# A change to a kernel

A Trainium2 kernel in raw Bass. Each change is traced through the code before it is run; then its result is given, and at the end why.

## The inputs

From the reference program:

~~~python
D_MODEL = 1024
BATCH = 1
SEQ = 512
DEPTH = 1
CTX_LEN = 256
GRID_W = 64
EPS = 1e-6
N_ATTN_HEADS = 8
ATTN_DH = 64
ATTN_DV = 2 * ATTN_DH
ATTN_QK_DIM = N_ATTN_HEADS * 2 * ATTN_DH
ATTN_V_DIM = N_ATTN_HEADS * ATTN_DV
ATTN_SCALE = ATTN_DH ** -0.5
ATTN_QBLOCK = 128
ROPE_THETA = 10000.0
ROPE_AXIS_DIM = ATTN_DH // 2
D_SSD = D_MODEL
SSD_HEADDIM = 64
SSD_HEADS = D_SSD // SSD_HEADDIM
SSD_GROUPS = 4
SSD_HPG = SSD_HEADS // SSD_GROUPS
SSD_STATE = 128
SSD_CONV_W = 3
SSD_CHUNK = 64
XBC_DIM = D_SSD + 2 * SSD_GROUPS * SSD_STATE
IN_SPLITS = (ATTN_QK_DIM, 2 * ATTN_QK_DIM, 2 * ATTN_QK_DIM + ATTN_V_DIM, 2 * ATTN_QK_DIM + ATTN_V_DIM + D_SSD, 2 * ATTN_QK_DIM + ATTN_V_DIM + D_SSD + XBC_DIM, 2 * ATTN_QK_DIM + ATTN_V_DIM + D_SSD + XBC_DIM + 2 * SSD_HEADS)
IN_COLS = IN_SPLITS[-1] + 2 * D_MODEL
N_EXPERTS = 64
EXPERT_FF = 256
SHARED_FF = 256
TOP_K = 8
N_EXPERT_GROUPS = 8
TOPK_GROUPS = 4
ROUTED_SCALE = 2.5
MOE_BLOCK = 128
DEPTH_2 = 2
HEAD_DIM = 64
def setup_inputs(seed=0):
    out = dict(first_inputs(seed))
    for name, value in second_inputs(seed + 1).items():
        if name != "x":
            out[name + "_2"] = value
    return out
def setup_inputs(seed=0):
    import zlib
    import numpy as np
    out = dict(_drawn_inputs(seed))
    spreads = {}
    factors = {'lam_k2': 2.92, 'd_skip': 2.817, 'conv_b_2': 4.95}
    for name, (base, spread) in spreads.items():
        noise = np.random.default_rng([zlib.crc32(name.encode()), seed]).standard_normal(out[name].shape)
        drawn = base * np.exp(spread * noise) if base else spread * noise
        out[name] = jnp.asarray(drawn.astype(out[name].dtype))
    for name, factor in factors.items():
        out[name] = (out[name] * factor).astype(out[name].dtype)
    return out
~~~

## The kernel

This version passes the check below. Parts that the changes do not touch are left out, as marked.

~~~python
import itertools
import numpy as np
import concourse.bass as bass
from concourse import mybir
from contextlib import ExitStack
F32 = mybir.dt.float32
ACT = mybir.ActivationFunctionType
ALU = mybir.AluOpType
AX = mybir.AxisListType.X
P = 128
D = 1024
KD = D // P
SEQ = 512
NT = SEQ // P
CTX = 256
NC = CTX // P
EPS = 1e-6
GW = 512
# ... lines 19 to 24 stand in the diff
    def __call__(self, eng, ins):
        self.n += 1
        ins.then_inc(self.sem, 1)
        eng.wait_ge(self.sem, self.n)
class Ring:
    def __init__(self, buf, landed, used):
        self.buf, self.landed, self.used = buf, landed, used
        self.sent, self.taken, self.owed = 0, 0, False
        self.filled = [0] * SLOTS
    def slot(self, n):
        return self.buf[:, n % SLOTS]
class Chip:
    def __init__(self, nc, ctx, t):
        self.nc, self.ctx, self.t = nc, ctx, t
        self.uid = 0
# ... lines 40 to 45 stand in the diff
        self.vlink = Link(self.sem("vector_step"))
        self.alink = Link(self.sem("scalar_step"))
        self.glink = Link(self.sem("pool_step"))
# ... lines 49 to 61 stand in the diff
        self.placed[id(tensor)] = (tensor, name, start, shape)
        return tensor
    def rounded(self, tensor):
        _, name, start, shape = self.placed[id(tensor)]
        self.uid += 1
        return self.nc.alloc_sbuf_tensor_at(f"{name}_r_{self.uid}", shape, F32R, offset=start)
    def over(self, tensor, name, shape, dt, skip=0):
        _, _, start, _ = self.placed[id(tensor)]
        self.uid += 1
        tensor = self.nc.alloc_sbuf_tensor_at(f"{name}_o_{self.uid}", shape, dt, offset=start + 4 * skip)
        self.placed[id(tensor)] = (tensor, name, start + 4 * skip, shape)
        return tensor
    def sem(self, name):
        self.uid += 1
        s = self.nc.alloc_semaphore(f"{name}_{self.uid}")
        self.sems.append(s)
        return s
    def lasting(self, name):
        self.uid += 1
        return self.nc.alloc_semaphore(f"{name}_{self.uid}")
# ... lines 82 to 114 left out
class SplitRing:
    def __init__(self, c):
        flat = c.ring.buf[:].rearrange("p s n -> p (s n)")
        self.raw = [flat[:, i * PART:(i + 1) * PART] for i in range(RAW_SLOTS)]
        self.landed = [c.sem(f"raw_landed{i}") for i in range(RAW_SLOTS)]
        self.high_ready, self.low_ready, self.used = c.sem("high_ready"), c.sem("low_ready"), c.sem("split_used")
        self.sizes, self.fill, self.filled = [], [], [0] * RAW_SLOTS
        self.highs = self.lows = self.taken = 0
        self.owed = self.debt = 0
        self.early = 0
        self.borrowed = {}
        self.kept, self.settled, self.lent = None, False, None
        self.high_made = self.low_made = False
# ... lines 128 to 141 left out
    def ahead(self, sp, tiles, pairs=()):
        first = len(self.sizes)
# ... lines 144 to 199 left out
        high, low = self.pair(n)
# ... lines 201 to 236 left out
class Begun:
    def __init__(self, h, pairs):
        self.h, self.pairs, self.slots = h, pairs, []
# ... lines 240 to 247 left out
class Opened:
    def __init__(self, h):
        self.h = h
# ... lines 251 to 301 left out
KA = A_W // P
# ... lines 303 to 305 left out
KF = FF // P
FT = 256
def dilated_attention(c, triples, pair, tiles):
    nc = c.nc
    J = len(triples)
    with ExitStack() as s:
        room = c.over(c.hT, "joint_room", [P, KD * SEQ], F32)
# ... lines 313 to 416 left out
def project_heads(c, jobs, src, ahead=None, given=None, spare=(), scratch=None, pool_work=None, beside=None, tables=None, late=None, first=None, begun=None, opened=None):
# ... lines 418 to 423 left out
    with ExitStack() as s:
# ... lines 425 to 522 left out
        def _(dve):
# ... lines 524 to 541 left out
            for i, (job, w) in enumerate(works):
# ... lines 543 to 552 left out
                if pending is not None:
                    finish(*pending)
                    pending = None
                if w["rope"]:
                    pending = r, i
                    r += 1
# ... lines 559 to 567 stand in the diff
        c.nc.scalar.activation(junk, c.x[:, t], ACT.Square, scale=1.0 / 32, accum_out=self.mean[:, t:t + 1]).then_inc(self.squared, 1)
    def root(self, c, pool, t):
        at = slice(t, t + 1)
        pool.wait_ge(self.squared, t + 1)
        c.nc.gpsimd.tensor_scalar(self.mean[:, at], self.mean[:, at], EPS, None, ALU.add).then_inc(self.lifted, 1)
        pool.wait_ge(self.lifted, t + 1)
        c.nc.gpsimd.tensor_tensor(self.rs[:, at], self.mean[:, at], c.half[:, 0:1], ALU.pow).then_inc(self.rooted, 1)
class Turn:
    def __init__(self, c, row, xg, rs, rooted, banks, high, low):
        self.row, self.xg, self.rs, self.rooted, self.banks, self.high, self.low = row, xg, rs, rooted, banks, high, low
        self.weighted, self.turned = c.sem("turn_weighted"), c.sem("turn_turned")
        self.highs, self.lows = c.sem("turn_high"), c.sem("turn_low")
    def weigh(self, c, dve, t):
# ... lines 581 to 584 left out
        c.nc.vector.scalar_tensor_tensor(self.xg[:, t % 2], c.x[:, t], self.rs[:, t:t + 1], self.row, ALU.mult, ALU.mult).then_inc(self.weighted, 1)
# ... lines 586 to 603 left out
class Residual:
    def __init__(self, c, s, gain, ft):
        self.gain, self.ft = gain, ft
        self.mean = c.sb(s, "branch_mean", [P, NT])
        self.rs = c.sb(s, "branch_rstd", [P, NT])
        self.done, self.squared, self.lifted = c.sem("res_done"), c.sem("res_squared"), c.sem("res_lifted")
        self.rooted, self.fed, self.added = c.sem("res_rooted"), c.sem("res_fed"), c.sem("res_added")
    def both(self, c, t):
        return c.ps[:, 2 * t:2 * t + 2]
    def square(self, c, act, t, rows):
# ... lines 614 to 619 left out
        c.nc.scalar.activation(self.ft[:, t % 2].rearrange("p (b n) -> p b n", b=2), self.both(c, t), ACT.Square, scale=1.0 / 32,
                               accum_out=self.mean[:, t:t + 1]).then_inc(self.squared, 1)
    def root(self, c, pool, t):
        at = slice(t, t + 1)
        pool.wait_ge(self.squared, t + 1)
        c.nc.gpsimd.tensor_scalar(self.mean[:, at], self.mean[:, at], EPS, None, ALU.add).then_inc(self.lifted, 1)
        pool.wait_ge(self.lifted, t + 1)
        c.nc.gpsimd.tensor_tensor(self.rs[:, at], self.mean[:, at], c.half[:, 0:1], ALU.pow).then_inc(self.rooted, 1)
# ... lines 628 to 634 left out
class Tail:
    def __init__(self, c, res, rows, turn):
        self.c, self.res, self.rows, self.turn = c, res, rows, turn
# ... lines 638 to 693 left out
class TailBegun(Tail):
    def __init__(self, c, res, rows, turn, begun):
        super().__init__(c, res, rows, turn)
        self.begun = begun
# ... lines 698 to 751 left out
class TurnPlain(Turn):
    def weigh(self, c, dve, t):
# ... lines 754 to 756 left out
        c.nc.vector.tensor_scalar(self.xg[:, t % 2], c.x[:, t], self.rs[:, t:t + 1], None, ALU.mult).then_inc(self.weighted, 1)
# ... lines 758 to 807 left out
        high, low = weights[hf]
# ... lines 809 to 818 left out
def project_norm(c, w, groups, lhs, gain, scratch, rows_of, ahead, begun, rows_late=None):
# ... lines 820 to 860 left out
DOWN = [(0, 4), (4, 2), (6, 4), (10, 4), (14, 4), (18, 4)]
def ffn(c, l, big, src, gain, next_rows, ahead, early, store, opened, following):
    nc, t = c.nc, c.t
    w_up, w_down = t["w_up_2"][l], t["w_down_2"][l]
    with ExitStack() as s:
# ... lines 866 to 893 left out
        own, first, second = (own_high, own_low), (src[0][:, 0:4], src[0][:, 4:8]), (src[1][:, 0:4], src[1][:, 4:8])
# ... lines 895 to 946 left out
        def _(act):
            def lhs_part(i):
# ... lines 949 to 952 left out
                first, n = DOWN[i]
                act.wait_ge(multd, min(KF, first + n))
                nc.scalar.activation(parts_of(i)[0], gT[:, first:first + n], ACT.Copy).then_inc(lhs_high, 1)
            c.split.high(c, act)
            for f in range(KF + 1):
# ... lines 958 to 961 left out
                if f < KF:
                    for v in range(2):
# ... lines 964 to 966 left out
                        ch = v * KF + f
                        nc.scalar.activation(a[:, f % 2, v], c.ps[:, 2 * (f % 4) + v], ACT.Identity, scale=conv[:, 2, ch:ch + 1],
                                             bias=bias[:, ch:ch + 1]).then_inc(begun, 1)
# ... lines 970 to 995 left out
        def _(dve):
            def lhs_part(i):
                dve.wait_ge(lhs_high, i + 1)
                first, n = DOWN[i]
                high, low = parts_of(i)
                nc.vector.tensor_tensor(low, gT[:, first:first + n], high.bitcast(F32), ALU.subtract).then_inc(lhs_low, 1)
            c.split.low(c, dve)
            for f in range(KF + 1):
                if f >= ready:
                    c.split.low(c, dve)
                if f < KF:
                    for v in range(2):
                        ch = v * KF + f
# ... lines 1009 to 1011 left out
                    for v in range(2):
                        ch = v * KF + f
# ... lines 1014 to 1034 left out
class TurnBeside:
    AFTER = (3, 5, 6, 7)
    BEFORE = {0: ((0, 1), ()), 4: ((2,), (0,)), 6: ((3,), (1,)), 7: ((), (2,))}
    def __init__(self, c, turn):
        self.c, self.turn = c, turn
# ... lines 1040 to 1058 left out
class ForgetBeside:
    def __init__(self, c, s, fx, t, lf):
        self.c, self.fx, self.t, self.lf = c, fx, t, lf
        self.bf = c.sb(s, "forget_bias", [P, B_HEADS])
        self.by_head = c.sb(s, "forget_by_head", [B_HEADS, SEQ])
        self.turned = c.sem("forget_turned")
        self.landed = c.sem("fox_landed")
        self.ready, self.summed, self.parted = c.sem("forget_ready"), c.sem("forget_summed"), c.sem("forget_parted")
# ... lines 1067 to 1118 left out
class FoxRoom:
    def __init__(self, c, big, rows, qT, kT, vp):
        self.qT, self.kT, self.vp = qT, kT, vp
        W = KD * SEQ
        self.pT = [big[:, i * 2 * SEQ:(i + 1) * 2 * SEQ].rearrange("p (s b n) -> p s b n", s=2, b=NT) for i in range(2)]
        self.qp = [c.over(big, "q_parts_even", [P, 2, SEQ], F32R, 2 * W), c.over(big, "q_parts_odd", [P, 2, SEQ], F32R, W)]
        self.kp = [c.over(big, "k_parts_even", [P, 2, SEQ], F32R, 2 * W + 2 * SEQ), None]
        self.pr = [c.over(big, f"probs{i}", [P, 2, SEQ], F32, at * SEQ) for i, at in enumerate((10, 12, 14, 20))]
        self.pick, self.pick_r = c.over(c.gate, "minus_head_plain", [P, B_HEADS, P], F32), c.over(c.gate, "minus_head", [P, B_HEADS, P], F32R)
        self.cT = c.over(rows, "cumulated_parts", [P, SEQ], F32R)
        self.ident_r = c.over(rows, "ident_rounded", [P, P], F32R, SEQ)
        self.causal_r = c.over(rows, "causal_rounded", [P, P], F32R, SEQ + P)
        z_e = c.over(rows, "forget_terms", [P, 2, NT, B_HEADS], F32, SEQ + 2 * P)
        self.z, self.e = z_e[:, 0], z_e[:, 1]
        self.chigh = c.over(rows, "cumulated_high", [3 * B_HEADS, SEQ], F32R, D)
        self.tri = c.over(rows, "triangles", [P, 3, P], F32, D + SEQ)
        self.prepared = c.sem("fox_prepared")
# ... lines 1136 to 1138 left out
    def prepare(self, c, pool, f):
        qp, kp, done = self.qp[f % 2], self.kp[f % 2], self.prepared
# ... lines 1141 to 1143 left out
        c.nc.gpsimd.tensor_copy(qp[:, 0], self.qT[:, f]).then_inc(done, 1)
        pool.wait_ge(done, 4 * f + 2)
        c.nc.gpsimd.tensor_tensor(kp[:, 1], self.kT[:, f], kp[:, 0].bitcast(F32), ALU.subtract).then_inc(done, 1)
        c.nc.gpsimd.tensor_tensor(qp[:, 1], self.qT[:, f], qp[:, 0].bitcast(F32), ALU.subtract).then_inc(done, 1)
# ... lines 1148 to 1152 left out
def fox(c, t, room):
# ... lines 1154 to 1156 left out
    pT, qp, kp, pr, vp = room.pT, room.qp, room.kp, room.pr, room.vp
# ... lines 1158 to 1160 left out
    with ExitStack() as s:
# ... lines 1162 to 1183 left out
        def _(pe):
            for n in range(U + 3):
                if n < U:
                    f, i = divmod(n, NT)
                    W = (i + 1) * P
                    if i == 0:
                        pe.wait_ge(room.prepared, 4 * (f + 1))
# ... lines 1191 to 1270 left out
def block2(c, out, y_dram, acc):
# ... lines 1272 to 1279 left out
    with ExitStack() as s2:
        kept = [c.over(acc, f"weight_part{i}", [P, PART], F32R, i * PART) for i in range(2)]
        kept += [c.sb(s2, f"weight_part{i}", [P, PART], F32R) for i in range(2, 4)]
        c.split.kept = kept if c.split.highs % 2 else kept[2:4] + kept[0:2]
        rows = c.sb(s2, "norm_rows", [P, 2, D])
# ... lines 1285 to 1294 stand in the diff
        def permuted(x, tile, z):
            return x[:, 4 * z:4 * z + 4].rearrange("p k (c u) -> p k c u", c=4)[:, :, :, 32 * tile:32 * tile + 32]
        class Dilated(Turn):
# ... lines 1298 to 1304 stand in the diff
                         [[(KD, FT, cols(t["w_qkv_a_2"][0], n * FT, FT))] for n in range(RAW_SLOTS)], rows[:, 1])
        with ExitStack() as s:
            plain = c.sb(s, "oT_parts", [P, 2, KA, SEQ])
            rounded = c.rounded(plain)
# ... lines 1309 to 1311 left out
            with ExitStack() as sa:
                qT = c.sb(sa, "qT", [P, KA, SEQ])
# ... lines 1314 to 1363 left out
        with ExitStack() as s:
# ... lines 1365 to 1375 left out
            with ExitStack() as sa:
                qT = c.sb(sa, "qT", [P, KD, SEQ])
# ... lines 1378 to 1396 left out
                room = FoxRoom(c, big, rows, qT, kT, vp)
# ... lines 1398 to 1444 left out
    half = rd // 2
# ... lines 1446 to 1474 left out
SSD_H, SSD_G, SSD_P = 16, 4, 64
TC = NC + NT
class EarlyExperts:
    def __init__(self, c):
        first, second = (c.ring.buf[:, i] for i in range(2))
        self.router = first[:, 0:KD * EXPERTS].rearrange("p (k n) -> p k n", n=EXPERTS)
        self.down = first[:, KD * EXPERTS:KD * EXPERTS + 2 * D].rearrange("p (k n) -> p k n", k=2)
        self.up = second.rearrange("p (v k n) -> p v k n", v=2, k=KD)
        self.router_in, self.up_in, self.down_in = (c.lasting(f"early_{n}") for n in ("router", "up", "down"))
# ... lines 1484 to 1489 left out
def block1_mixer(c, early):
    nc, t = c.nc, c.t
    w_in = t["w_in"][0]
    with ExitStack() as s1:
        hcT = c.sb(s1, "hc_high", [P, KD, CTX], F32R)
        low = c.sb(s1, "h_low", [P, KD, SEQ])
        lowc = c.sb(s1, "hc_low", [P, KD, CTX])
        lam = c.sb(s1, "minus_lambda", [P, 1])
# ... lines 1498 to 1510 stand in the diff
        hc_flat = [a[:].rearrange("p k n -> p (k n)") for a in hc]
        o_parts = (c.rounded(oT), c.rounded(o_low))
        opened = diff_attention(c, w_in, h, hc, lam, o_low, o_parts, subln, hc_flat)
        c.clear_sems()
        merge(c, w_in, h, yT, o_parts, cond, early, opened)
COND, ADA_B, PRE_MIX, PRE_FFN, SSD_GAIN, TAPS, CONV_B, SUBLN = 0, 16, 64, 72, 80, 88, 136, 152
COLUMNS = 153
def front(c, h, hc, low, lowc, lam, cond, subln, ssd_gain, yT, xt, btok, bT, cT, taps, bias, loads, conv_first):
    nc, t = c.nc, c.t
    flat = lambda a: a[:].rearrange("p a b -> p (a b)")
    with ExitStack() as s:
        slots = [c.ring.buf[:, 0], c.ring.buf[:, 1], flat(yT), flat(xt)[:, 0:KD * GW]]
        slots = [x.rearrange("p (k n) -> p k n", n=GW) for x in slots]
        ctx_tok = flat(xt)[:, KD * GW:KD * GW + NC * D].rearrange("p (t d) -> p t d", d=D)
        room = flat(btok)
# ... lines 1526 to 1535 left out
        ss = spare[:, 1640:1640 + TC]
        rs = spare[:, 1648:1648 + TC]
# ... lines 1538 to 1560 left out
        def _(sp):
# ... lines 1562 to 1570 left out
            sp.dma_start(ctx_tok, t["ctx"][0].rearrange("(t p) d -> p t d", p=P)).then_inc(ctx_in, 16)
# ... lines 1572 to 1623 left out
        def _(act):
            def square(i):
                if i:
                    act.wait_ge(summed, i)
                nc.scalar.activation(sq, src[i], ACT.Square, scale=1.0 / 32, accum_out=ss[:, i:i + 1]).then_inc(summed, 1)
# ... lines 1629 to 1631 left out
            def high(k):
                m = mcol[k // 4][:, :, k % 4]
                nc.scalar.activation(h[0][:, k], low[:, k], ACT.Identity, scale=m[:, 0, 0:1], bias=m[:, 1, 0:1]).then_inc(highs, 1)
                nc.scalar.activation(hc[0][:, k], lowc[:, k], ACT.Identity, scale=m[:, 0, 1:2], bias=m[:, 1, 1:2]).then_inc(highs, 1)
            act.wait_ge(columns_in, 16)
            nc.scalar.activation(cond[:], columns[:, COND:COND + 16].rearrange("p (k w) -> p k w", w=2), ACT.Silu).then_inc(silud, 1)
# ... lines 1638 to 1647 left out
            act.wait_ge(taken_v, TC)
            act.wait_ge(taken_a, TC)
# ... lines 1650 to 1659 left out
        def _(pool):
            for n, (a, z) in enumerate(((0, 2), (2, NT), (NT, TC))):
                pool.wait_ge(summed, z)
                nc.gpsimd.tensor_scalar(ss[:, a:z], ss[:, a:z], EPS, None, ALU.add).then_inc(lifted, 1)
                pool.wait_ge(lifted, n + 1)
                pool.wait_ge(halved, 1)
                nc.gpsimd.tensor_tensor(rs[:, a:z], ss[:, a:z], c.half[:, 0:z - a], ALU.pow).then_inc(rooted, 1)
        @block.vector
        def _(dve):
            L = lambda ins: c.vlink(dve, ins)
            def scale(i):
# ... lines 1671 to 1673 left out
                nc.vector.tensor_scalar(xs[:, i % 2], src[i], rs[:, i:i + 1], None, ALU.mult).then_inc(scaled, 1)
# ... lines 1675 to 1695 left out
            def parts(k):
# ... lines 1697 to 1700 left out
                nc.vector.tensor_scalar(tmpc[:, k % 2], lowc[:, k], m[:, 0, 1:2], m[:, 1, 1:2], ALU.mult, ALU.add).then_inc(tmps, 1)
# ... lines 1702 to 1706 left out
                nc.vector.tensor_tensor(hc[1][:, k], tmpc[:, k % 2], hc[0][:, k].bitcast(F32), ALU.subtract).then_inc(lows, 1)
# ... lines 1708 to 1734 left out
            dve.wait_ge(taken_v, TC)
            dve.wait_ge(taken_a, TC)
# ... lines 1737 to 1749 left out
            dve.wait_ge(ready, 4)
            for k in range(4, KD):
                parts(k)
# ... lines 1753 to 1759 stand in the diff
    bT = c.sb(s0, "B_T", [P, SSD_G, CTX + SEQ])
    cT = c.sb(s0, "C_T", [P, SSD_G, SEQ])
    dt = c.sb(s0, "dt", [P, TC, 2 * SSD_H])
    da = c.sb(s0, "dt_a", [P, TC, 2 * SSD_H])
# ... lines 1764 to 1770 stand in the diff
        btok = c.sb(s, "B_tokens", [P, TC, SSD_G * P])
        with ExitStack() as b:
            taps = c.sb(b, "taps", [P, 3, 16])
            bias = c.sb(b, "conv_bias", [P, 16])
            arow = c.sb(b, "a_row", [P, 2 * SSD_H])
            dbias = c.sb(b, "dt_bias", [P, 2 * SSD_H])
            spare = c.rounded(hs[1])
            c.split.kept = [spare[:, n] for n in range(NT)]
            def loads(sp, landed):
                sp.dma_start(arow[:], t["a_log"].rearrange("a d h -> a (d h)").to_broadcast([P, 2 * SSD_H])).then_inc(landed, 16)
                sp.dma_start(dbias[:], t["dt_bias"].rearrange("a d h -> a (d h)").to_broadcast([P, 2 * SSD_H])).then_inc(landed, 16)
                sp.dma_start(tri[:], t["tri"].rearrange("a p n -> p a n")).then_inc(landed, 16)
                sp.dma_start(drow[:], t["d_skip"].to_broadcast([P, SSD_H])).then_inc(landed, 16)
                return 4
            first(btok, bT, cT, taps, bias, loads, conv_tiles(w_in))
            conv_project(c, w_in, h, hc, xt, bT, cT, btok, taps, bias, yT[:].rearrange("p k n -> p (k n)"))
            with ExitStack() as bb:
# ... lines 1788 to 1820 left out
                def _(act):
                    c.split.high(c, act)
                    nc.scalar.activation(arow[:], arow[:], ACT.Exp).then_inc(step, 1)
                    for n, (bank, a, z) in enumerate(((3, 0, CTX), (4, CTX, CTX + SEQ))):
                        act.wait_ge(across, n + 1)
                        nc.scalar.activation(raw[:, a:z], c.ps[0:2 * SSD_H, bank, 0:z - a], ACT.Copy).then_inc(rawed, 1)
# ... lines 1827 to 1834 left out
                def _(dve):
# ... lines 1836 to 1844 left out
                    nc.vector.tensor_tensor(da[:], dt[:], arow[:].unsqueeze(1).to_broadcast([P, TC, 32]), ALU.mult).then_inc(step, 1)
# ... lines 1846 to 1848 left out
        xd = c.over(btok, "x_dt", [P, 3, 2, GP], F32, 3 * 2 * HG * P + P + 2 * GP + SSD_G * NT)
        heads4 = lambda a: a.rearrange("p (h q) -> p h q", q=SSD_P)
        spread = c.sem("so_spread")
        def rows_of(i):
            tile, g = units[i]
            return xt[:, tile + NC, g * GP:(g + 1) * GP]
        def spread_spin(spin, i):
            tile, g = units[i]
            for d, m in ((0, LE), (1, GE)):
                nc.gpsimd.tensor_tensor(spin[:, d], tri[:, m:m + 1].to_broadcast([P, HG, P]),
                                        da[:, tile + NC, 16 * d + HG * g:16 * d + HG * (g + 1)].unsqueeze(2).to_broadcast([P, HG, P]), ALU.mult)
        def spread_x(xd, i):
            tile, g = units[i]
            for d in range(2):
                last = nc.gpsimd.tensor_tensor(heads4(xd[:, d]), heads4(rows_of(i)),
# ... lines 1864 to 1871 stand in the diff
            kept = c.sem("st_kept")
            block = b.enter_context(nc.Block())
            x_parts, gate_parts, xt_parts = c.rounded(c.x), c.rounded(c.gate), c.over(xt, "xt_part", [P, PART], F32R)
            lent = [x_parts[:].rearrange("p t d -> p (t d)")[:, i * PART:(i + 1) * PART] for i in range(2)]
# ... lines 1876 to 1878 left out
            for n in range(5):
                plan.append((0, n, max(n - 1, 0), max(n - 2, 0) if n else None))
                plan.append((1, (1, 0, 5, 4, 3)[n], (3, 3, 2, 1, 0)[n], (None, 3, 3, 2, 1)[n]))
            @block.sync
            def _(sp):
# ... lines 1884 to 1890 stand in the diff
                for i in range(1, len(plan), 2):
                    if i >= 2:
                        act.wait_ge(outer, i - 1)
                    to, rows, weights = weighs(i)
                    for hd in range(SSD_H):
# ... lines 1896 to 1901 left out
            def _(pool):
                pool.wait_ge(wt_ready, 2)
                for i in range(0, len(plan), 2):
# ... lines 1905 to 1909 left out
                    nc.gpsimd.tensor_tensor(to.rearrange("p (h q) -> p h q", q=SSD_P), rows.rearrange("p (h q) -> p h q", q=SSD_P),
                                            weights.unsqueeze(2).to_broadcast([P, SSD_H, SSD_P]), ALU.mult).then_inc(weighted[0], 1)
# ... lines 1912 to 1914 left out
            def _(pe):
                for i, (d, ch, _, _) in enumerate(plan):
# ... lines 1917 to 1921 left out
                    for g in range(SSD_G):
                        last = nc.tensor.matmul(c.ps[:, 2 * (i % 2) + g // 2, (g % 2) * GP:(g % 2 + 1) * GP],
                                                btok[:, ch, g * P:(g + 1) * P], xw[:, i % 2, g * GP:(g + 1) * GP], start=True, stop=True)
                    last.then_inc(outer, 1)
                warm(c, 7, 14)
# ... lines 1927 to 1934 stand in the diff
                    new = hs[d][:, to]
                    psum = c.ps[:, 2 * (i % 2):2 * (i % 2) + 2].rearrange("p b n -> p (b n)")
                    if frm is None:
                        dve.wait_ge(outer, i + 1)
                        nc.vector.tensor_copy(new, psum).then_inc(kept, 1)
                    else:
                        L(nc.vector.tensor_tensor(new.rearrange("p (h q) -> p h q", q=SSD_P), hs[d][:, frm].rearrange("p (h q) -> p h q", q=SSD_P),
                                                  ex[:, ch, 64 + 16 * d:80 + 16 * d].unsqueeze(2).to_broadcast([P, SSD_H, SSD_P]), ALU.mult))
                        dve.wait_ge(outer, i + 1)
                        nc.vector.tensor_tensor(new, new, psum, ALU.add).then_inc(kept, 1)
# ... lines 1945 to 1955 stand in the diff
        cb = [cb_own[:].unsqueeze(1), tri[:, ONES:ONES + 1]]
        c.split.buffers(c, s)
        done = c.sem("so_products")
# ... lines 1959 to 1968 left out
        block = s.enter_context(nc.Block())
# ... lines 1970 to 1974 left out
        def _(pool):
            def root(j):
                at = slice(j, j + 1)
                pool.wait_ge(squared, j + 1)
                nc.gpsimd.tensor_scalar(rs[:, at], rs[:, at], EPS, None, ALU.add).then_inc(lifted, 1)
                pool.wait_ge(lifted, j + 1)
                nc.gpsimd.tensor_tensor(rs[:, at], rs[:, at], c.half[:, 0:1], ALU.pow).then_inc(rooted, 1)
# ... lines 1982 to 2028 left out
        def _(act):
            def square(j):
# ... lines 2031 to 2033 left out
                nc.scalar.activation(sq, rows_of(j), ACT.Square, scale=1.0 / 16, accum_out=rs[:, j:j + 1]).then_inc(squared, 1)
            c.split.high(c, act)
            for i in range(U):
# ... lines 2037 to 2044 left out
                nc.scalar.activation(sz[i % 2], c.ps[:, b + 1, 0:GP], ACT.Silu).then_inc(silud, 1)
# ... lines 2046 to 2048 left out
        def _(dve):
# ... lines 2050 to 2054 left out
            for i in range(U + 1):
# ... lines 2056 to 2064 left out
                if i:
                    j = i - 1
                    tile, g = units[j]
                    ch = tile + NC
# ... lines 2069 to 2077 left out
                    nc.vector.tensor_tensor(rows_of(j), skip, c.ps[:, 4 * (j % 2), GP:2 * GP], ALU.add).then_inc(ready, 1)
# ... lines 2079 to 2092 left out
def z_tiles(w_in):
    GP = D // SSD_G
# ... lines 2095 to 2099 left out
def conv_project(c, w_in, h, hc, xt, bT, cT, btok, taps, bias, scratch):
    nc = c.nc
    N = 16
    ALL = CTX + SEQ
# ... lines 2104 to 2189 left out
                    dve.wait_ge(turned, j + 1)
                    nc.vector.tensor_copy(tokens(j, 0, 4), c.ps[:, 4 + 2 * (j % 2)].rearrange("p (t n) -> p t n", n=P)).then_inc(taken_v, 1)
def diff_attention(c, w_in, h, hc, lam, o_low, o_parts, gcol, hc_flat):
# ... lines 2193 to 2199 stand in the diff
            rope = c.sb(sa, "rope", [P, 2, SEQ])
            rot = c.sb(sa, "rotation", [P, P])
            rot_r = c.rounded(rot)
# ... lines 2203 to 2206 left out
            opened = [Opened(h) for _ in range(2)]
            for hh in range(2):
                with ExitStack() as sh:
                    qT = c.sb(sh, "qT", [P, 4, SEQ])
                    kT = c.sb(sh, "kT", [P, 4, ALL])
                    v = c.sb(sh, "v", [P, TC, GW])
                    parts = list(zip(h, hc))
                    turns = (rope[:, 0], rope[:, 1], rot_r[:])
                    kl = c.rounded(kT)
                    xr = c.rounded(c.x)[:].rearrange("p t d -> p (t d)")
                    kh = xr[:, 0:4 * ALL].rearrange("p (h n) -> p h n", n=ALL)
                    qp = xr[:, 4 * ALL:4 * D].rearrange("p (i x n) -> p i x n", i=4, x=2)
                    def part_keys(pool, roped, left):
                        parted = c.sem("keys_parted")
                        for f in range(4):
                            pool.wait_ge(roped, 5 + f)
                            pool.wait_ge(left, f + 1)
                            nc.gpsimd.tensor_copy(kh[:, f], kT[:, f]).then_inc(parted, 1)
# ... lines 2225 to 2236 left out
                    for n in range(2):
                        jobs.append(([(KD, FT2, cols(w_in, Q0 + hh * GW + n * FT2, FT2))], [work(qT[:, f], turns, f, False, 64 ** -0.5) for f in (2 * n, 2 * n + 1)]))
                    for n in range(2):
                        jobs.append(([(KD, FT2, cols(w_in, K0 + hh * GW + n * FT2, FT2))],
                                     [work(kT[:, f, CTX:], turns, f, False) for f in (2 * n, 2 * n + 1)] +
                                     [work(kT[:, f, 0:CTX], None, f, True) for f in (2 * n, 2 * n + 1)]))
                    for n in range(2):
                        jobs.append(([(KD, FT2, cols(w_in, V0 + hh * GW + n * FT2, FT2))], [token_work(tile, n) for tile in range(TC)]))
                    if hh == 0:
                        c.split.lend(second)
                    project_heads(c, jobs, None, given=parts, scratch=[x.rearrange("p i d -> p (i d)").rearrange("p (i n) -> p i n", n=GW) for x in (c.gate[:], c.rounded(c.gate)[:])],
                                  pool_work=part_keys, tables=(tables, landed, 32, rot_r[:], rot[:]) if hh == 0 else None, opened=opened[0] if hh else None)
                    if hh == 0:
                        following = [[(KD, FT2, cols(w_in, c0 + GW + n * FT2, FT2))] for c0 in (Q0, K0) for n in range(2)]
                        c.split.lend(second)
# ... lines 2252 to 2260 stand in the diff
    U = len(units)
    halves_of = slice(0, 64), slice(64, P)
    with ExitStack() as s:
        pr = c.sb(s, "probs", [P, 3, 2, ALL])
        prT = scratch[:, 0:2 * ALL].rearrange("p (i t n) -> p i t n", i=2, t=TC)
        sq = scratch[:, 2 * ALL:2 * ALL + P]
        ob = scratch[:, 2 * ALL + P:2 * ALL + 4 * P].rearrange("p (i n) -> p i n", n=P)
        o_high, o_low_r = o_parts
        mx = c.sb(s, "minus_maxima", [P, 2, 2])
# ... lines 2270 to 2275 stand in the diff
        maxed = c.sem("du_maxed")
        expd = c.sem("du_exp")
        mixed = c.sem("du_mixed")
# ... lines 2279 to 2286 left out
        block = s.enter_context(nc.Block())
# ... lines 2288 to 2298 left out
        def _(pool):
            def root(j):
# ... lines 2301 to 2303 left out
                nc.gpsimd.tensor_scalar(ss[:, at], ss[:, at], EPS, None, ALU.add).then_inc(lifted, 1)
                pool.wait_ge(lifted, j + 1)
                nc.gpsimd.tensor_tensor(ss[:, at], ss[:, at], c.half[:, 0:1], ALU.pow).then_inc(rooted, 1)
            def low(j):
                pool.wait_ge(out_high, j + 1)
                nc.gpsimd.tensor_tensor(place(o_low_r, j), place(o_low, j), place(o_high, j).bitcast(F32), ALU.subtract).then_inc(out_low, 1)
            def parts(i):
# ... lines 2311 to 2320 left out
                nc.gpsimd.tensor_copy(qp[:, i % 4, 0], qT[:, h, tok]).then_inc(parted, 1)
                pool.wait_ge(parted, 2 * i + 1)
                nc.gpsimd.tensor_tensor(qp[:, i % 4, 1], qT[:, h, tok], qp[:, i % 4, 0].bitcast(F32), ALU.subtract).then_inc(parted, 1)
# ... lines 2324 to 2390 left out
        def _(act):
            def take_out(m):
                act.wait_ge(out_turned, m + 1)
                nc.scalar.activation(place(o_low, m), c.ps[:, 7, 3 * P:4 * P], ACT.Copy, scale=gcol[:]).then_inc(out_full, 1)
            def high_out(m):
                act.wait_ge(out_full, m + 1)
                nc.scalar.activation(place(o_high, m), place(o_low, m), ACT.Copy).then_inc(out_high, 1)
            for i in range(1, U + 6):
# ... lines 2399 to 2422 left out
                if 0 <= j < U:
                    act.wait_ge(boxed, j + 1)
                    nc.scalar.activation(sq, ob[:, j % 3], ACT.Square, scale=P ** -0.5, accum_out=ss[:, j:j + 1]).then_inc(squared, 1)
# ... lines 2426 to 2430 left out
        def _(dve):
            L = lambda ins: c.vlink(dve, ins)
            for i in range(1, U + 5):
                e, k, m = i - 1, i - 2, i - 5
                if m >= 0:
                    dve.wait_ge(rooted, m + 1)
                    nc.vector.tensor_scalar(ob[:, m % 3], ob[:, m % 3], ss[:, m:m + 1], None, ALU.mult).then_inc(scaled, 1)
# ... lines 2438 to 2451 left out
def merge_tiles(c):
    t = c.t
    w_in, w_attn, w_ssd = t["w_in"][0], t["w_branch_attn"][0], t["w_branch_ssd"][0]
    return [[(KD, P, cols(src, c0 + i * P, P)) for src, c0 in kind] for i in range(KD)
            for kind in (((w_in, G0), (w_in, G0 + D)), ((w_attn, 0), (w_ssd, 0)))]
def merge(c, w_in, h, yT, o_parts, cond, early, opened):
    nc, t = c.nc, c.t
    with ExitStack() as s:
        mT = c.sb(s, "mergedT", [P, KD, SEQ])
        x_back = c.sem("x_back")
        with ExitStack() as b:
# ... lines 2463 to 2470 left out
            rs = c.sb(b, "rstd", [P, NT])
# ... lines 2472 to 2512 left out
            def _(pe):
# ... lines 2514 to 2523 left out
                for i in range(KD):
                    b0 = 4 * (i % 2)
                    for pair in range(2):
                        first = i == 0 and pair == 0
# ... lines 2528 to 2561 left out
            def _(act):
# ... lines 2563 to 2578 left out
                for n, at in enumerate(pieces):
                    if n == 2:
                        act.wait_ge(left, KD)
                    nc.scalar.activation(o_parts[0][:, at], mT[:, at], ACT.Copy).then_inc(m_high, 1)
# ... lines 2583 to 2586 left out
            def _(dve):
                L = lambda ins: c.vlink(dve, ins)
                def m_part(n):
                    at = pieces[n]
                    dve.wait_ge(m_high, n + 1)
                    nc.vector.tensor_tensor(o_parts[1][:, at], mT[:, at], o_parts[0][:, at].bitcast(F32), ALU.subtract).then_inc(m_low, 1)
                def step(j):
# ... lines 2594 to 2596 left out
                    if k == 0:
                        if q >= 2:
                            dve.wait_ge(collected, q - 1)
                        nc.vector.tensor_scalar(acc[q % 2], w, cond[:, k, 0:1], None, ALU.mult).then_inc(stepped, 1)
                    else:
                        dve.wait_ge(stepped, j)
                        nc.vector.scalar_tensor_tensor(acc[q % 2], w, cond[:, k, 0:1], acc[q % 2], ALU.mult, ALU.add).then_inc(stepped, 1)
                def finish(q):
# ... lines 2605 to 2611 left out
                    elif q == 2:
                        nc.vector.tensor_tensor(c.shift2[:], c.ps[:, bank, 0:KD], c.shift2[:], ALU.add).then_inc(finished, 1)
                    else:
                        nc.vector.tensor_tensor(c.scale2[:], c.ps[:, bank, 0:KD], c.scale2[:], ALU.add).then_inc(finished, 1)
# ... lines 2616 to 2674 left out
def experts(c, s, h_dram, table, y_dram, acc, early):
# ... lines 2676 to 2687 left out
    def carve(shape, dt=F32, parts=P, at=None):
# ... lines 2689 to 2707 left out
    sg, sel, mask, key, wt, dest = (carve([NT, E]) for _ in range(6))
# ... lines 2709 to 3343 left out
def combine_norm(c, y_dram, acc, turn, rows, load_row, ahead, room):
    nc = c.nc
    HALF = TOP_K // 2
    with ExitStack() as s:
        got = c.sb(s, "expert_rows", [P, 4, HALF, D])
        junk = c.sb(s, "squares", [P, D])
        mean = c.sb(s, "ffn_mean", [P, NT])
        rs = c.sb(s, "ffn_rstd", [P, NT])
# ... lines 3352 to 3407 left out
        def _(act):
            def square(t):
# ... lines 3410 to 3412 left out
                nc.scalar.activation(junk[:], acc[:, t], ACT.Square, scale=1.0 / 32, accum_out=mean[:, t:t + 1]).then_inc(squared, 1)
# ... lines 3414 to 3432 left out
        def _(pool):
            def root(t):
                at = slice(t, t + 1)
                pool.wait_ge(squared, t + 1)
                nc.gpsimd.tensor_scalar(mean[:, at], mean[:, at], EPS, None, ALU.add).then_inc(lifted, 1)
                pool.wait_ge(lifted, t + 1)
                nc.gpsimd.tensor_tensor(rs[:, at], mean[:, at], c.half[:, 0:1], ALU.pow).then_inc(rooted, 1)
# ... lines 3440 to 3531 left out
~~~

## The check

Each version is built for the chip and then run in the instruction-level simulator with its race detector on. The run must end, and the outputs must be finite and agree with the reference within bounds. A version can fail by a data race, a semaphore race, a deadlock, NaN or inf, wrong values, a read of memory that it has not written, or a refusal by the build. The simulator fills memory that was never written with NaN and refuses most reads of bytes that still belong to an earlier tile. The race detector takes semaphore waits and drains, with what follows from them, as order. Queue order serves between TensorE's matmuls and transposes, except in the row-tile case below; on another engine it does not order a compute instruction's write after an earlier compute instruction's read, whatever the distance. It also counts as data races, when nothing orders them, two engines on one PSUM bank and 32-partition quadrant, reads included; two matmuls from different row tiles of one tiling mode into one bank and quadrant; and two Pool instructions in which different Q7 cores both read or both write the same 16 partitions, the cores being counted from each operand's start partition. A wait on an engine's compute instruction covers its earlier compute instructions. Most reads of SBUF or PSUM bytes last written under another tensor's name are refused, padding included.

## Change 1, to the kernel above

~~~diff
--- before.py
+++ after.py
@@ -19,6 +19,7 @@
 SLOTS = 2
 F32R = mybir.dt.float32r
 RAW_SLOTS, PART = 4, 2048
+LINE = 256
 class Link:
     def __init__(self, sem):
         self.sem, self.n = sem, 0
@@ -40,6 +41,10 @@
         self.sems = []
         self.placed = {}
         self.ps = ctx.enter_context(nc.psum_tensor("banks", [P, 8, GW], F32))
+        self.shift2 = self.sb(ctx, "shift2", [P, KD])
+        self.scale2 = self.sb(ctx, "scale2", [P, KD])
+        self.half = self.sb(ctx, "minus_half", [P, 8])
+        self.pre_ffn = self.sb(ctx, "pre_ffn", [P, KD])
         self.x = self.sb(ctx, "x_tok", [P, NT, D])
         self.hT = self.sb(ctx, "hT", [P, KD, SEQ])
         self.ident = self.sb(ctx, "ident", [P, P])
@@ -49,13 +54,16 @@
         self.ring = Ring(self.sb(ctx, "weights", [P, SLOTS, KD * GW]),
                          [self.sem(f"weights_landed{i}") for i in range(SLOTS)], self.sem("weights_used"))
         self.gate = self.sb(ctx, "gate_rows", [P, 2, D])
-        self.shift2 = self.sb(ctx, "shift2", [P, KD])
-        self.scale2 = self.sb(ctx, "scale2", [P, KD])
         self.split = SplitRing(self)
-        self.half = self.sb(ctx, "minus_half", [P, 8])
-        self.pre_ffn = self.sb(ctx, "pre_ffn", [P, KD])
         self.sems = []
-    def sb(self, ctx, name, shape, dt=F32):
+    def line_up(self, ctx):
+        gap = -((self.nc.sbuf_base + 31) // 32 * 32) % LINE
+        if gap:
+            self.uid += 1
+            ctx.enter_context(self.nc.sbuf_tensor(f"gap_{self.uid}", [P, gap // 4], F32))
+    def sb(self, ctx, name, shape, dt=F32, lined=True):
+        if lined and shape[0] == P and int(np.prod(shape[1:])) >= 2 * P:
+            self.line_up(ctx)
         self.uid += 1
         start = (self.nc.sbuf_base + 31) // 32 * 32
         tensor = ctx.enter_context(self.nc.sbuf_tensor(f"{name}_{self.uid}", shape, dt))
@@ -559,9 +567,9 @@
             if pending is not None:
                 finish(*pending)
 class Rows:
-    def __init__(self, c, s, rs):
+    def __init__(self, c, s, rs, mean=None):
         self.rs = rs
-        self.mean = c.sb(s, "mean_square", [P, NT])
+        self.mean = c.sb(s, "mean_square", [P, NT]) if mean is None else mean
         self.squared, self.lifted = c.sem("rows_squared"), c.sem("rows_lifted")
         self.rooted = c.sem("rows_rooted")
     def square(self, c, act, t, junk):
@@ -1285,10 +1293,10 @@
         hl = c.sb(s2, "h_low", [P, KD, SEQ], F32R)
         hh = c.rounded(c.hT)
         h = (hh, hl)
-        rs = c.sb(s2, "rstd", [P, NT])
+        rs, mean = c.shift2[:, 0:NT], c.scale2[:, 0:NT]
         rows_back = c.sem("rows_back")
         def plain_turn(b, row_ap, xg):
-            squares = Rows(c, b, rs)
+            squares = Rows(c, b, rs, mean)
             return squares, Turn(c, row_ap, xg, rs, squares.rooted, own_banks,
                                  lambda tile, z: hh[:, 4 * z:4 * z + 4, tile * P:(tile + 1) * P],
                                  lambda tile, z: hl[:, 4 * z:4 * z + 4, tile * P:(tile + 1) * P])
@@ -1298,7 +1306,7 @@
             def half(self, c, tile, z):
                 return c.ps[:, self.banks(tile, z)].rearrange("p (k u c) -> p k c u", k=4, c=4)
         with ExitStack() as s:
-            squares = Rows(c, s, rs)
+            squares = Rows(c, s, rs, mean)
             turn = Dilated(c, rows[:, 0], c.sb(s, "x_gained", [P, 2, D]), rs, squares.rooted, lambda tile, z: 4 + 2 * (tile % 2) + z,
                            lambda tile, z: permuted(hh, tile, z), lambda tile, z: permuted(hl, tile, z))
             combine_norm(c, y_dram, acc, turn, squares, lambda sp, landed: row(sp, rows[:, 0], gains[0, 0:1], landed),
@@ -1498,13 +1506,14 @@
         cond = c.sb(s1, "conditions", [P, KD, 2])
         subln = c.sb(s1, "subln_gain", [P, 1])
         ssd_gain = c.sb(s1, "ssd_gain", [P, KD])
+        drow = c.sb(s1, "d_skip", [P, SSD_H])
         h = (c.rounded(c.hT), c.rounded(low))
         hc = (hcT, c.rounded(lowc))
         yT = c.sb(s1, "yT", [P, KD, SEQ])
         with ExitStack() as s:
             xt = c.sb(s, "x_ssd", [P, TC, D])
             with ExitStack() as st:
-                ssd(c, st, w_in, h, hc, xt, yT, lambda *room: front(c, h, hc, low, lowc, lam, cond, subln, ssd_gain, yT, xt, *room))
+                ssd(c, st, w_in, h, hc, xt, yT, drow, lambda *room: front(c, h, hc, low, lowc, lam, cond, subln, ssd_gain, yT, xt, *room))
             plain_transpose(c, lambda tile: xt[:, NC + tile], NT, KD, lambda k, tile: yT[:, k, tile * P:(tile + 1) * P], lambda k: ssd_gain[:, k:k + 1],
                             ahead=[[(KD, FT2, cols(w_in, c0 + n * FT2, FT2))] for c0 in (Q0, K0) for n in range(2)])
         oT, o_low = c.sb(s1, "oT", [P, KD, SEQ]), c.sb(s1, "oT_low", [P, KD, SEQ])
@@ -1753,7 +1762,7 @@
             dve.wait_ge(lamd, 3)
             L(nc.vector.tensor_tensor(lam[:], le[:, 1:2], le[:, 0:1], ALU.subtract))
             nc.vector.tensor_scalar(lam[:], lam[:], -LAM_INIT, None, ALU.add)
-def ssd(c, s0, w_in, h, hc, xt, yT, first):
+def ssd(c, s0, w_in, h, hc, xt, yT, drow, first):
     nc, t = c.nc, c.t
     HG = SSD_H // SSD_G
     GP = HG * SSD_P
@@ -1764,7 +1773,6 @@
     tri = c.sb(s0, "triangles", [P, 5, P])
     LE, GT, GE, LT, ONES = range(5)
     ex = c.sb(s0, "decays", [P, TC, 6 * SSD_H])
-    drow = c.sb(s0, "d_skip", [P, SSD_H])
     hs = [yT[:].rearrange("p k n -> p (k n)").rearrange("p (t d) -> p t d", d=D),
           c.sb(s0, "states_backward", [P, NT, D])]
     with ExitStack() as s:
@@ -1864,8 +1872,9 @@
                                                dt[:, tile + NC, 16 * d + HG * g:16 * d + HG * (g + 1)].unsqueeze(2).to_broadcast([P, HG, SSD_P]), ALU.mult)
             last.then_inc(spread, 1)
         with ExitStack() as b:
-            wt = c.sb(b, "end_weights", [P, TC, 2 * SSD_H])
-            xw = c.sb(b, "x_weighted", [P, 2, D])
+            wt = [ex[:, :, n:n + 16] for n in (16, 48)]
+            c.sb(b, "room_below", [P, 184])
+            xw = c.sb(b, "x_weighted", [P, 2, D], lined=False)
             weighted = [c.sem(f"st_weighted{i}") for i in range(2)]
             outer = c.sem("st_outer")
             wt_ready = c.sem("st_weights")
@@ -1884,7 +1893,7 @@
                 c.split.ahead(sp, z_tiles(w_in))
             def weighs(i):
                 d, ch, _, _ = plan[i]
-                return xw[:, i % 2], xt[:, ch], wt[:, ch, 16 * d:16 * d + 16]
+                return xw[:, i % 2], xt[:, ch], wt[d][:, ch]
             @block.scalar
             def _(act):
                 act.wait_ge(wt_ready, 2)
@@ -1927,8 +1936,8 @@
             @block.vector
             def _(dve):
                 L = lambda ins: c.vlink(dve, ins)
-                nc.vector.tensor_tensor(wt[:, :, 0:16], dt[:, :, 0:16], ex[:, :, 16:32], ALU.mult).then_inc(wt_ready, 1)
-                nc.vector.tensor_tensor(wt[:, :, 16:32], dt[:, :, 16:32], ex[:, :, 48:64], ALU.mult).then_inc(wt_ready, 1)
+                for d in range(2):
+                    nc.vector.tensor_tensor(wt[d], dt[:, :, 16 * d:16 * d + 16], wt[d], ALU.mult).then_inc(wt_ready, 1)
                 for i, (d, ch, to, frm) in enumerate(plan):
                     if i >= 2:
                         dve.wait_ge(kept, i - 1)
@@ -1945,11 +1954,11 @@
                     if i == 3:
                         c.split.low_ahead(c, dve)
     with ExitStack() as s:
-        kept_rooms = [c.sb(s, "dt_a_masked_room", [P, 3, 2, HG, P])]
+        kept_rooms = [c.sb(s, "dt_a_masked_room", [P, 3, 2, HG, P], lined=False)]
         cb_own = c.sb(s, "masked_CB", [P, P])
-        off = c.sb(s, "from_states", [P, 2 * GP])
+        off = c.sb(s, "from_states", [P, 2 * GP], lined=False)
         rs = c.sb(s, "z_rstd", [P, SSD_G * NT])
-        kept_rooms.append(c.sb(s, "x_dt_room", [P, 3, 2, GP]))
+        kept_rooms.append(c.sb(s, "x_dt_room", [P, 3, 2, GP], lined=False))
         assert [c.placed[id(a)][2] for a in kept_rooms] == [c.placed[id(a)][2] for a in (spin, xd)]
         lent = [bT[:, i, 0:CTX] for i in range(SSD_G)]
         sz, sq, skip = lent[0:2], lent[2], lent[3]
@@ -2193,7 +2202,6 @@
     nc, t = c.nc, c.t
     ALL = CTX + SEQ
     with ExitStack() as s:
-        ss = c.sb(s, "sum_squares", [P, 2, 4 * NT])
         second = [a[:, 4:8].rearrange("p k n -> p (k n)") for a in o_parts]
         scratch = c.gate[:].rearrange("p i d -> p (i d)")
         with ExitStack() as sa:
@@ -2252,9 +2260,9 @@
                     else:
                         following = merge_tiles(c)
                         c.split.lend(hc_flat)
-                    diff_units(c, hh, qT, qp, kh, kl, v, o_low, o_parts, ss[:, hh], lam, gcol, scratch, following, opened[hh])
+                    diff_units(c, hh, qT, qp, kh, kl, v, o_low, o_parts, lam, gcol, scratch, following, opened[hh])
     return opened[1]
-def diff_units(c, hh, qT, qp, kh, kl, v, o_low, o_parts, ss, lam, gcol, scratch, following, opened):
+def diff_units(c, hh, qT, qp, kh, kl, v, o_low, o_parts, lam, gcol, scratch, following, opened):
     nc = c.nc
     ALL = CTX + SEQ
     units = [(tile, h) for tile in range(NT) for h in range(4)]
@@ -2270,6 +2278,7 @@
         ls = c.sb(s, "sums", [P, 3, 2])
         rl = c.sb(s, "one_over_sums", [P, 4, 2])
         ratio = c.sb(s, "ratios", [P, 2])
+        ss = c.sb(s, "sum_squares", [P, 4 * NT])
         parted = c.sem("du_q_parted")
         scored = c.sem("du_scored")
         closed = c.sem("du_shared_bank_closed")
~~~

### Trace

1. Hunks in order.
- `LINE = 256` is a new constant.
- `Chip.__init__`: `shift2`, `scale2`, `half` and `pre_ffn` move from the end to the front of SBUF. `line_up` inserts a gap tensor before large [P, ...] tensors, and `sb` gains `lined`.
- `Rows` takes an optional `mean`.
- `block2`: `rs` and `mean` become `c.shift2[:, 0:NT]` and `c.scale2[:, 0:NT]`, shared by both users of `Rows`.
- `block1_mixer`: `drow` is allocated in `s1` and passed to `ssd`, which drops its own.
- State phase of `ssd`: `wt` becomes views of `ex` columns 16:32 and 48:64; a filler of 184 words precedes `xw`, which is not lined; `weighs` indexes `wt[d][:, ch]`; the vector products are in place.
- Product phase: `lined=False` on three tensors, with the placement assert kept.
- `diff_attention`: `ss` moves into `diff_units` as [P, 16].

2. `line_up`. `gap = -(rounded base) % 256` is a multiple of 32, so `gap // 4` is whole. The gap tensor starts at the same rounded base, and `start` is computed in `sb` after it. Do `placed`, `rounded` and `over` then still match? Yes: `start` is read after the gap is entered. `self.placed` and `self.uid` exist before the first `self.sb` call.

3. Placement assert. `spin` and `xd` lie over `btok`. `btok` holds 6*512 = 3072 words and is lined. The tensor before it, `states_backward`, is lined and 16384 bytes long, so the base is already a multiple of 256 and `btok` gets no gap. After `s` closes, the first kept room starts unlined at that same base. The next are `cb_own` 128 words (under 256, never lined), `off` 512, `rs` 16. 3072 + 128 + 512 + 16 = 3728 words, which equals `3*2*HG*P + P + 2*GP + SSD_G*NT`. Had `off` or the last room been lined, the assert would break; `lined=False` closes it.

4. `xd` reaches past `btok`: bytes 14912 to 21056 relative to `btok`, while `btok` ends at 12288. What lies there? Before: `wt` 12288..13056, `xw` 13056..21248. Now: filler 12288..13024, `xw[:, 0]` 13024..17120, `xw[:, 1]` 17120..21216. `xd` slot 0 is 14912..16960, inside `xw[:, 0]` both before and now; slot 1 (16960..19008) straddled the halves before and does so now; slot 2 was and is in `xw[:, 1]`. So each slot overlaps the same half or halves of `xw`, and all of `xd` is inside the reserved room. The lines that issue `spread_x` against `outer` are left out; the set of buffers they must wait for does not change.

5. Space at that peak, in bytes, taking the base as 0. Front: 128 small + 128 gap, `x` 16384, `hT` 16384, `ident` 512, ring 32768, gate 8192 = 74496. `s1`: `hcT` 8192, `low` 16384, `lowc` 8192, small ones 32+64+32+32+64 = 224 with gap 32, `yT` 16384 = 49408, running 123904. `xt` 24576: 148480. `bT` 12288, `cT` 8192, `dt` 768, `da` 768, `tri` 2560, `ex` 2304, backward states 16384 = 43264: 191744. `btok` 12288 + 736 + 8192 = 21216: 212960. The Trainium skill's SBUF page gives 224 KiB less 16 KiB of descriptor scratch, about 208 KiB. It just fits, with next to nothing over; a base of up to 128 is absorbed by the first gap. The filler of 184 words instead of 192 saves 32 bytes there.

6. Product phase: 191744 + 21056 = 212800, under 200 bytes left. What `c.split.buffers` allocates there is left out; the phase grew by only 160 bytes.

7. Attention phase: 123904 + `oT` and `o_low` 32768 = 156672; `rope` 4096, `rot` 512, `qT` 8192, `kT` 12288, `v` 12288 give 194048; `probs` 18432 gives 212480; `mx`, `ls`, `rl`, `ratio` at 32 each and `ss` 64 give 212672. No gap arises, since every preceding large size is a multiple of 256. It fits as far as the printed allocations go. The expert and second block totals cannot be formed.

8. `wt` in `ex`. The first vector instructions compute `wt[d] = dt * wt[d]` over identical elements, so each read is of the old value at the same address. Columns 16:32 and 48:64 are disjoint, so the two instructions do not meet. The vector loop later reads `ex[:, ch, 64 + 16 * d:80 + 16 * d]`, columns 64:96, untouched. ScalarE and Pool consumers wait with `act.wait_ge(wt_ready, 2)` and `pool.wait_ge(wt_ready, 2)`; two increments still exist. Plan entry 0 uses `wt[0][:, 0]`, entry 1 (d=1, ch=1) uses `wt[1][:, 1]`, entry 9 (ch=3) `wt[1][:, 3]`: all shape [P, 16] as before, and `unsqueeze(2)` holds. Does the product phase read columns 16:32 or 48:64 as raw decays? Its lines for `ex` are left out; the printed uses give those two groups to the end weights only.

9. `rs` and `mean` in `block2`. Bytes of `shift2` are written by `root` (`self.rs[:, at]`) after ScalarE's `accum_out` writes `mean`; the chain `squared` to `lifted` to `rooted` orders the reads. Both are plain F32 SBUF, legal for Pool. Are the modulation values still needed? `merge` fills `shift2` and `scale2`; the FFN they modulate is in `experts`, before `block2`, whose arguments include `y_dram`. No printed line of `block2` reads them as modulation. Could two `Rows` be live at once on the shared `mean`? They already shared `rs`, and the `Dilated` one belongs to `combine_norm`, which sits in its own `ExitStack`; later turns come in later stages.

10. `drow`. It is loaded in `loads`, which closes over the parameter `drow`; it is counted in `return 4` as before. The sole printed call passes it in position.

11. `ss`. Each `diff_units` call writes `ss[:, j:j + 1]` through `accum_out`, and `root(j)` comes after that, so the fresh allocation is never read unwritten. Sixteen columns for U = 16 units match the old `ss[:, hh]`. Both signature and call drop the argument.

12. Weighing. No fault follows from the printed lines. The riskiest new access is the in-place `wt[d]` over `ex`; it is closed by the two `wt_ready` increments with waits for 2 and by later printed reads being in columns 64:96. The tightest constraint is the space in the state phase, which the sum closes. The remaining doubt is a refusal for space in a phase whose allocations are not printed, or a hidden read of overwritten decays. The forecast is that the version passes.

Verdict before the run: it passes the check (chance of passing: 80 in 100).

### Result

The version passed the check. It also gave the right result on a Trainium2 chip.

## Why change 1 passed

A near version failed with a data race:

~~~text
RaceCondition: Single-core race (core 0)
WRITE(x_dt_o_100_1796) without proper synchronization with prior op WRITE(x_weighted_102) which is Activation instruction #176, but this WRITE is only synchronized with Activation instructions through #175.
Prior Instruction I-1885 : ACT Activation wait:S[st_outer_105]>=8 out=[dt.float32@x_weighted_102_set+1024:[[2048, 128], [1, 64]]] in=[dt.float32@x_ssd_39_set+3072:[[6144, 128], [1, 64]], 0, dt.float32@decays_45_set+336:[[576, 128], [1, 1]], 0] func=ActivationFunctionType.Copy 
[cut]
~~~

From that version to this one:

~~~diff
--- before.py
+++ after.py
@@ -58,5 +58,5 @@
         self.sems = []
     def line_up(self, ctx):
-        gap = -self.nc.sbuf_base % LINE
+        gap = -((self.nc.sbuf_base + 31) // 32 * 32) % LINE
         if gap:
             self.uid += 1
@@ -1874,4 +1874,5 @@
         with ExitStack() as b:
             wt = [ex[:, :, n:n + 16] for n in (16, 48)]
+            c.sb(b, "room_below", [P, 184])
             xw = c.sb(b, "x_weighted", [P, 2, D], lined=False)
             weighted = [c.sem(f"st_weighted{i}") for i in range(2)]
~~~

The tightest place is `x_dt`, laid over the bytes of `x_weighted`. In bytes from the start of `btok`, `xd` begins at 14912: slot 0 is 14912 to 16960, slot 1 ends at 19008 and slot 2 at 21056. With `c.sb(b, "room_below", [P, 184])`, 736 bytes, `xw` starts at 13024 and its halves meet at 17120. Slot 0 therefore lies wholly in `xw[:, 0]`, 160 bytes below `xw[:, 1]`. The old `wt` tensor, 768 bytes, did the same job: the halves met at 17152.

The near version had no filler, so `xw` began at 12288 and the halves met at 16384. The message's prior write is I-1885, which waits `S[st_outer_105]>=8` and writes `x_weighted_102_set+1024`. That is plan entry 9, first head, in `xw[:, 1]`, bytes 16384 to 16640. Only slot 0 of `x_dt` covers those bytes. Its write was ordered with Activation instructions only through #175, while I-1885 is #176.

With the filler that entry starts at 17120, outside slot 0. The rule comes from the message and from the check as stated: two engines writing the same bytes need a semaphore order. The wait before the slot 0 spread is on a line left out; likely it covers the last use of `xw[:, 0]` only.

The trace in hindsight. The forecast was right. Step 4 decided it: "each slot overlaps the same half or halves of `xw`", and its byte ranges recount correctly. It did not test what happens without the filler. Step 12 ranked the in-place `wt[d]` as riskiest, while the near run broke on `xw`.

One statement is false, in step 3: "Had `off` or the last room been lined, the assert would break". `off` starts 12800 bytes after `btok`, a multiple of 256, so lining it adds no gap; only the last room, at 14912, would move, by 192 bytes.

The sums 212960, 212800 and 212672 recount. Steps 4, 6, 8 and 9 rest partly on left-out lines. The pass settles the space doubt of steps 5 to 7, and the run on the chip also gave the right result.

To carry over. When a tensor ahead of a buffer is removed in a kernel that lays a later tensor over that buffer, recompute which half each overlaid slot touches and whether the existing waits cover that half's last writer.
